# A change to a kernel

A Trainium2 kernel in Tile. Each change is traced through the code before it is run; then its result is given, and at the end why.

## The inputs

From the reference program:

~~~python
D_MODEL = 1024
BATCH = 1
SEQ = 1024
DEPTH = 2
DEC_BATCH = 8
DEC_SEQ = 1
PAST_LEN = 8192
PAGE_SIZE = 128
N_CONV_LAYERS = (DEPTH + 1) // 2
N_SSM_LAYERS = DEPTH // 2
CONV_WIDTH = 31
EXPAND = 2
D_INNER = EXPAND * D_MODEL
HEAD_DIM_SSM = 64
N_HEADS_SSM = D_INNER // HEAD_DIM_SSM
N_GROUPS_SSM = 8
HEADS_PER_GROUP = N_HEADS_SSM // N_GROUPS_SSM
D_STATE = 128
SSM_CONV_WIDTH = 4
SSM_CONV_DIM = D_INNER + 2 * N_GROUPS_SSM * D_STATE
SSM_IN_DIM = D_INNER + SSM_CONV_DIM + N_HEADS_SSM
CHUNK = 128
D_FF = ((8 * D_MODEL // 3 + 255) // 256) * 256
PLE_DIM = 256
EPS = 1e-6
kernel_name = "hybrid_conformer_mamba2_decode_step"
~~~

The reference program's inputs, by name, type and shape:

~~~text
x_prompt: float32 [1, 1024, 1024]
x_sample: float32 [8, 1, 1024]
p_prompt: float32 [2, 1, 1024, 256]
p_sample: float32 [2, 8, 1, 256]
state_conv_mixer: float32 [1, 8, 30, 1024]
state_ssm: float32 [1, 8, 32, 64, 128]
state_ssm_conv: float32 [1, 8, 3, 4096]
g_mix: float32 [2, 1024]
g_ffn: float32 [2, 1024]
g_ple: float32 [2, 1024]
g_final: float32 [1024]
cv_w_pw1: float32 [1, 1024, 2048]
cv_b_pw1: float32 [1, 2048]
cv_w_dw: float32 [1, 31, 1024]
cv_b_dw: float32 [1, 1024]
cv_ln_g: float32 [1, 1024]
cv_ln_b: float32 [1, 1024]
cv_w_pw2: float32 [1, 1024, 1024]
cv_b_pw2: float32 [1, 1024]
ssm_w_in: float32 [1, 1024, 6176]
ssm_w_conv: float32 [1, 4, 4096]
ssm_b_conv: float32 [1, 4096]
ssm_dt_bias: float32 [1, 32]
ssm_a_log: float32 [1, 32]
ssm_d: float32 [1, 32]
ssm_norm_g: float32 [1, 2048]
ssm_w_out: float32 [1, 2048, 1024]
ffn_w_gate: float32 [2, 1024, 2816]
ffn_w_up: float32 [2, 1024, 2816]
ffn_w_down: float32 [2, 2816, 1024]
ple_w_proj: float32 [2, 256, 1024]
ple_w_gate: float32 [2, 1024, 1024]
~~~

## The kernel

This version passes the check below. Parts that the changes do not touch are left out, as marked.

~~~python
from contextlib import ExitStack
from itertools import chain
import concourse.bass as bass
import concourse.tile as tile
from concourse import mybir
from concourse._compat import with_exitstack
F32 = mybir.dt.float32
F32R = mybir.dt.float32r
AF = mybir.ActivationFunctionType
ALU = mybir.AluOpType
AX = mybir.AxisListType
PSUM = bass.MemoryType.PSUM
DRAM = bass.MemoryType.DRAM
P = 128
D = 1024
KT = D // P
SEQ = 1024
NS = 8
T = SEQ + NS
DFF = 2816
CW = 31
NH = 32
# ... lines 23 to 28 stand in the diff
NF = DFF // P
FF_CHUNKS = (4, 4, 4, 4, 3, 3)
EPS = 1e-6
TAPPED = ()
SCALED_LATER = (0, 1, 2)
FILL = (2, 4, 4)
BANDS = (1, 2, 3)
WEB = 6
LOWG = ()
BANDED = tuple(m for m in range(KT) if m not in TAPPED)
VEC = {}
def _vec(name, n):
    VEC[name] = (sum(v[1] for v in VEC.values()), n)
for _name, _n in (("g_mix", 16), ("g_ffn", 16), ("g_ple", 16), ("g_final", 8), ("b_pw1", 16),
                  ("b_dw", 8), ("ln_g", 8), ("ln_b", 8), ("b_pw2", 8),
# ... lines 44 to 47 left out
def trunk_kernel(ctx: ExitStack, tc: tile.TileContext, I, O):
    nc = tc.nc
    V, S, G, TE = nc.vector, nc.scalar, nc.gpsimd, nc.tensor
    const = ctx.enter_context(tc.tile_pool(name="const", bufs=1))
    wp = ctx.enter_context(tc.tile_pool(name="wp", bufs=2))
    up = ctx.enter_context(tc.tile_pool(name="up", bufs=1, side="right"))
    dram = ctx.enter_context(tc.tile_pool(name="scr", bufs=1, space=DRAM))
    proj_d = [dram.tile([KT, P, T], F32, name=f"proj{i}") for i in range(2)]
    h_d = [dram.tile([KT, P, T], F32, name=f"h_d{i}") for i in range(2)]
    hid_d = [[dram.tile([P, T], F32, name=f"hid{i}_{f}") for f in range(NF)] for i in range(2)]
    r_d = dram.tile([KT, P, T], F32, name="r_d")
    y_d = [dram.tile([P, SEQ], F32, name=f"y_d{k}") for k in range(16)]
    ac_d = dram.tile([256 * P], F32, name="ac_d")
    bc_d = [dram.tile([NS * 256], F32, name=f"bc_d{g}") for g in range(NG)]
    vec = const.tile([P, NVEC], F32, name="vec")
    ident = const.tile([P, P], F32, name="ident")
    umask = const.tile([P, P], F32, name="umask")
    far = const.tile([P, P], F32, name="far")
    lraw = const.tile([P, P], F32, name="lraw")
    ones = const.tile([P, P], F32, name="ones")
    mean = const.tile([P, P], F32, name="mean")
    eps = const.tile([P, 1], F32, name="eps")
    V.memset(ones, 1.0)
    V.memset(mean, 1.0 / D)
# ... lines 72 to 77 stand in the diff
        nc.sync.dma_start(out=ident, in_=I["ident"])
        nc.sync.dma_start(out=umask, in_=I["umask"])
        nc.sync.dma_start(out=lraw, in_=I["lmask"])
        S.activation(out=far, in_=lraw, func=AF.Copy, scale=1e30)
    def col(name, i, n=1):
        o = VEC[name][0] + i
        return vec[:, o:o + n]
    def phases(t):
        v = t.rearrange("p (o c) -> p o c", c=PH)
        return v[:, :, :P], v[:, :, P]
    def as32(t):
        return t.bitcast(F32)
    def split(raw, hi, lo, scale=None, eng=V):
        if scale is None:
            S.activation(out=hi, in_=raw, func=AF.Copy)
            eng.tensor_tensor(out=lo, in0=raw, in1=as32(hi), op=ALU.subtract)
        else:
            S.activation(out=hi, in_=raw, func=AF.Copy, scale=scale)
            V.scalar_tensor_tensor(out=lo, in0=raw, scalar=scale, in1=as32(hi), op0=ALU.mult, op1=ALU.subtract)
    def slab(src, n, extra=None, bufs=2):
        raw = wp.tile([P, 1024], F32, name="wraw", tag="wraw")
        if extra is None:
            hi = wp.tile([P, 1024], F32R, name="whi", tag="whi")
            lo = wp.tile([P, 1024], F32R, name="wlo", tag="wlo")
        else:
            hi = extra.tile([P, 1024], F32R, name="xhi", tag="xhi", bufs=bufs)
            lo = extra.tile([P, 1024], F32R, name="xlo", tag="xlo", bufs=bufs)
        nc.sync.dma_start(out=raw[:, :n], in_=src)
        split(raw[:, :n], hi[:, :n], lo[:, :n])
        return hi[:, :n], lo[:, :n]
# ... lines 108 to 111 left out
    def product(out, w, m, xs, o, n):
        wh, wl = w
        k = len(xs)
        for i, (xh, xl) in enumerate(xs):
            mm3(out, wh[:, i, m:m + P], wl[:, i, m:m + P], xh[:, o:o + n], xl[:, o:o + n], i == 0, i == k - 1)
    def kview(w, k):
        return tuple(a.rearrange("p (k m) -> p k m", k=k) for a in w)
    queue = []
    def later(k, fn):
        queue.append([k, fn])
# ... lines 122 to 129 left out
    def behind(ins, *others):
        for x in others:
            tc.add_manual_dep(ins.ins, x.ins.name,
                              mybir.DependencyInfo(mybir.DependencyClass.NoSync, mybir.DependencyReason.DATA))
        return ins
    npool = []
    stats = []
    def open_norms(pool):
        npool[:] = [pool]
        stats[:] = [pool.tile([P, T], F32, name=f"stat{i}") for i in range(3)]
    class Norm:
        def __init__(self, ps):
            self.ps = ps
            self.acc = stats[0]
            stats[1], stats[2] = stats[2], stats[1]
            self.rstd = stats[1]
            self.seen = set()
            self.tail = None
        def add(self, x, o, n, eng=G, square=None):
            if square is not None:
                if o not in self.seen:
                    self.seen.add(o)
                    return square.tensor_tensor(out=self.acc[:, o:o + n], in0=x, in1=x, op=ALU.mult)
                sq = npool[0].tile([P, 384], F32, name="sq", tag="sq", bufs=2)
                square.tensor_tensor(out=sq[:, :n], in0=x, in1=x, op=ALU.mult)
            elif o not in self.seen:
                self.seen.add(o)
                return S.activation(out=self.acc[:, o:o + n], in_=x, func=AF.Square)
            else:
                sq = npool[0].tile([P, 384], F32, name="sq", tag="sq", bufs=2)
                self.squared = S.activation(out=sq[:, :n], in_=x, func=AF.Square)
            return eng.tensor_tensor(out=self.acc[:, o:o + n], in0=self.acc[:, o:o + n], in1=sq[:, :n], op=ALU.add)
        def add_last(self, x, n):
            sq = npool[0].tile([P, 384], F32, name="sq", tag="sq", bufs=2)
            S.activation(out=sq[:, :n], in_=x, func=AF.Square)
            self.tail = sq[:, :n]
        def finish(self, o, n):
            st = self.ps.tile([P, 512], F32, name="st", tag="st", bufs=1)
            TE.matmul(st[:, :n], lhsT=mean, rhs=self.acc[:, o:o + n], start=True, stop=self.tail is None)
            if self.tail is not None:
                TE.matmul(st[:, :n], lhsT=mean, rhs=self.tail, start=False, stop=True)
                self.tail = None
            r = self.rstd[:, o:o + n]
            root = S.activation(out=r, in_=st[:, :n], func=AF.Sqrt, bias=eps)
            return root, V.reciprocal(out=r, in_=r)
    def utile(k, dtype=F32R):
        return up.tile([P, T], dtype, name="u", tag="ua" if k < 4 else "ub", bufs=KT)
    U = [(utile(k), utile(k)) for k in range(KT)]
    def scaled_split(x, g, rstd, u, o, n, eng=V):
        uh, ul = u
        t = npool[0].tile([P, 384], F32, name="un", tag="un", bufs=2)
        V.scalar_tensor_tensor(out=t[:, :n], in0=x[:, o:o + n], scalar=g, in1=rstd[:, o:o + n],
                               op0=ALU.mult, op1=ALU.mult)
        split(t[:, :n], uh[:, o:o + n], ul[:, o:o + n], eng=eng)
    def ple_load(i, pt, stage, blocks=BLK, ks=(0, 1)):
        for o, n in blocks:
            for k in ks:
                raw = stage(k, o, n)
                nc.sync.dma_start(out=raw, in_=I["p"][i, k, :, o:o + n])
                split(raw, pt[k][0][:, o:o + n], pt[k][1][:, o:o + n])
    def ple_products(pool, ps, i, pt, tag, halves=(0, 1), w=None):
        for s in halves:
            w = w or kview(slab(I["w_proj"][i, s], 1024), 2)
            for mm in range(4):
                m = 4 * s + mm
                stg = pool.tile([P, T], F32, name="pstg", tag=tag, bufs=3 if tag == "v" else 2)
                for o, n in BLK:
                    a = ps.tile([P, 512], F32, name="a", tag="mm")
                    product(a[:, :n], w, mm * P, pt, o, n)
                    S.activation(out=stg[:, o:o + n], in_=a[:, :n], func=AF.Copy)
                nc.scalar.dma_start(out=proj_d[i][m], in_=stg)
                yield
            w = None
    OPS = ("B11", "B21", "T2", "T1", "T3", "T4", "B22")
    class Entry:
        def __init__(self, i, ps, xe):
            self.i, self.ps, self.xe = i, ps, xe
            self.rest = ExitStack()
            self.np = self.rest.enter_context(tc.tile_pool(name=f"fn{i}", bufs=1, side="right", reuse_waits="tile"))
            hb = self.rest.enter_context(tc.tile_pool(name=f"fb{i}", bufs=1, side="right", reuse_waits="tile"))
            self.tp = self.rest.enter_context(tc.tile_pool(name=f"ft{i}", bufs=1, side="right", reuse_waits="tile"))
            self.first = ExitStack()
            ha = self.first.enter_context(tc.tile_pool(name=f"fa{i}", bufs=1, side="right", reuse_waits="tile"))
            self.h = [[p.tile([P, HT], F32, name=f"h{x}{m}") for m in range(KT)] for x, p in (("b", hb), ("a", ha))][::-1]
            self.rstd = [None, None]
            self.acc = [None, None]
            self.X = [{}, {}]
        def add(self, j, m, b):
            i = self.i
            o = QT * b
            x = self.h[j][m][:, o:o + QT]
# ... lines 221 to 234 stand in the diff
                TE.matmul(st[:, :QT], lhsT=mean, rhs=self.acc[j][:, o:o + QT], start=True, stop=True)
                r = self.rstd[j][:, o:o + QT]
                S.activation(out=r, in_=st[:, :QT], func=AF.Sqrt, bias=eps)
                V.reciprocal(out=r, in_=r)
        def slot(self, j, op, x):
            if j == 0 and op != "T4":
                return self.xe.tile([P, T], F32R, name=f"x{op}{x}", tag="xe", bufs=12)
            if j == 0:
                tag = "ua"
            else:
                tag = "ua" if op in ("B11", "B21", "T2") else "ub"
            return up.tile([P, T], F32R, name=f"x{op}{x}", tag=tag, bufs=KT)
        def prepare(self, j):
            i, h, r = self.i, self.h[j], self.rstd[j]
            def scaled(name, k0):
                t = self.tp.tile([P, 4, HT], F32, name=name)
                for k in range(4):
                    V.scalar_tensor_tensor(out=t[:, k], in0=h[k0 + k], scalar=col("g_ffn", 8 * i + k0 + k), in1=r,
                                           op0=ALU.mult, op1=ALU.mult)
                return t[:, :, :QT], t[:, :, QT:]
            def operand(op, src):
                hi, lo = (self.slot(j, op, x).rearrange("p (k t) -> p k t", k=4) for x in "hl")
                split(src, hi, lo)
                self.X[j][op] = hi, lo
            b11, b12 = scaled("b1", 0)
            operand("B11", b11)
            b21, b22 = scaled("b2", 4)
            operand("B21", b21)
            V.tensor_tensor(out=b11, in0=b12, in1=b11, op=ALU.subtract)
            t2 = self.tp.tile([P, 4, QT], F32, name="t2")
            V.tensor_tensor(out=t2, in0=b22, in1=b11, op=ALU.subtract)
            operand("T2", t2)
            operand("T1", b11)
            V.tensor_tensor(out=b12, in0=b22, in1=b12, op=ALU.subtract)
            operand("T3", b12)
            V.tensor_tensor(out=b21, in0=b21, in1=t2, op=ALU.subtract)
            operand("T4", b21)
            operand("B22", b22)
    STEPS7 = (("A", "A11", "B11"), ("B", "A12", "B21"), ("A", "S2", "T2"), ("C", "S1", "T1"),
              ("A", "S3", "T3"), ("A", "A22", "T4"), ("C", "S4", "B22"))
    def gate_up(i, entry, ps):
        with ExitStack() as stack:
            def sub(name):
                return stack.enter_context(tc.tile_pool(name=f"{name}{i}", bufs=1, reuse_waits="tile"))
            def weights(f, pool):
                rg = wp.tile([P, 1024], F32, name="wraw", tag="wraw")
                ru = wp.tile([P, 1024], F32, name="wraw", tag="wraw")
                nc.sync.dma_start(out=rg, in_=I["w_gate"][i, f])
                nc.sync.dma_start(out=ru, in_=I["w_up"][i, f])
                W = {}
                def put(names, src, p, tag):
                    n = 512 * len(names)
                    hi, lo = (p.tile([P, n], F32R, name=f"{tag}{x}", tag=f"{tag}{x}") for x in "hl")
                    split(src, hi, lo)
                    for q, name in enumerate(names):
                        W[name] = tuple(t[:, 512 * q:512 * q + 512].rearrange("p (k m) -> p k m", k=4) for t in (hi, lo))
                hi, lo = wp.tile([P, 1024], F32R, name="whi", tag="whi"), wp.tile([P, 1024], F32R, name="wlo", tag="wlo")
                split(rg, hi, lo)
                for q, name in enumerate(("A11", "A12")):
                    W[name] = tuple(t[:, 512 * q:512 * q + 512].rearrange("p (k m) -> p k m", k=4) for t in (hi, lo))
# ... lines 295 to 298 left out
                V.tensor_tensor(out=s2, in0=s1, in1=rg[:, :512], op=ALU.subtract)
                put(("S2", "S1"), sa, pool, "wa")
                V.tensor_tensor(out=s3, in0=rg[:, :512], in1=ru[:, :512], op=ALU.subtract)
                V.tensor_tensor(out=s4, in0=rg[:, 512:], in1=s2, op=ALU.subtract)
# ... lines 303 to 305 left out
            def units(us):
                state = [dict() for _ in us]
                for bank_, a, x in STEPS7:
                    for (f, j, W), d in zip(us, state):
                        if bank_ not in d:
                            d[bank_] = ps.tile([P, 512], F32, name=f"p{bank_}", tag="mm")[:, :QT]
# ... lines 312 to 316 left out
                        xh, xl = entry.X[j][x]
# ... lines 318 to 321 left out
            def evict(f, j, d, a):
                pool = small[j % len(small)]
                def e(name):
                    return pool.tile([P, QT], F32, name=name)
# ... lines 326 to 328 left out
                elif a == "A12":
                    s = d["s1"] = e("s1")
                    V.tensor_tensor(out=s, in0=d["B"], in1=d["p1"], op=ALU.add)
                    S.activation(out=s, in_=s, func=AF.Silu)
# ... lines 333 to 339 left out
                elif a == "A22":
                    d["hid"] = pool.tile([P, HT], F32, name="hid")
                    V.tensor_tensor(out=d["hid"][:, :QT], in0=d["A"], in1=d["s1"], op=ALU.mult)
                elif a == "S4":
                    s = d["u2"]
                    V.tensor_tensor(out=s, in0=d["C"], in1=s, op=ALU.add)
                    S.activation(out=s, in_=s, func=AF.Silu)
                    V.tensor_tensor(out=d["hid"][:, QT:], in0=s, in1=d["u3"], op=ALU.mult)
                    nc.sync.dma_start(out=hid_d[i][f][:, HT * j:HT * j + HT], in_=d["hid"])
# ... lines 349 to 351 left out
            entry.finish(1)
            entry.prepare(1)
            units([(0, 0, W)])
            units([(0, 1, W)])
            entry.rest.close()
            pools.append(sub("gb"))
            small.append(sub("gf"))
# ... lines 359 to 361 left out
    def ffn(i, entry, ps, xs):
        gate_up(i, entry, ps)
        xs.close()
        hs = ExitStack()
        open_norms(hs.enter_context(tc.tile_pool(name=f"np{i}f", bufs=1, side="right", reuse_waits="tile")))
        hpool = hs.enter_context(tc.tile_pool(name=f"hp{i}f", bufs=1, side="right", reuse_waits="tile"))
        h = [hpool.tile([P, T], F32, name=f"h{m}") for m in range(KT)]
        with tc.tile_pool(name=f"ffn{i}", bufs=2, reuse_waits="tile") as pool:
            starts = [sum(FF_CHUNKS[:c]) for c in range(len(FF_CHUNKS))]
            last = len(FF_CHUNKS) - 1
            def hidden(c):
                out = []
                for f in range(starts[c], starts[c] + FF_CHUNKS[c]):
                    raw = pool.tile([P, T], F32, name="hraw", tag="hraw")
                    nc.sync.dma_start(out=raw, in_=hid_d[i][f])
                    hl = [pool.tile([P, T], F32R, name="hh", tag="hh", bufs=6) if c == last else
                          up.tile([P, T], F32R, name="hh", tag="ub" if c % 2 else "ua", bufs=KT) for _ in "hl"]
                    split(raw, *hl)
                    out.append(tuple(hl))
                return out
            def down(c, s, extra=None):
                k = FF_CHUNKS[c]
                o0 = starts[c] * P * D + s * P * k * 256
                src = I["w_down"][i, o0:o0 + P * k * 256].rearrange("(p x) -> p x", p=P)
                return kview(slab(src, k * 256, extra), k)
            def add_down(w, mm, m, hid, o, n):
                a = ps.tile([P, 512], F32, name="a", tag="mm")
                product(a[:, :n], w, mm * P, hid, o, n)
# ... lines 390 to 392 left out
            for m in range(KT):
                nc.sync.dma_start(out=h[m], in_=h_d[i][m])
            for c in range(last):
                for s in range(4):
                    w = down(c, s)
                    for mm in range(2):
                        for o, n in BLK:
                            add_down(w, mm, 2 * s + mm, hid, o, n)
# ... lines 401 to 404 left out
            with tc.tile_pool(name=f"ffx{i}", bufs=2, reuse_waits="tile") as xp:
                norm = Norm(ps)
                ws = []
                for o, n in BLK:
                    for m in range(KT):
                        if o == 0 and m % 2 == 0:
                            ws.append(down(last, m // 2, xp if m >= 4 else None))
                        add_down(ws[m // 2], m % 2, m, hid, o, n)
                        norm.add(h[m][:, o:o + n], o, n)
                        split(h[m][:, o:o + n], u[m][0][:, o:o + n], u[m][1][:, o:o + n],
                              scale=col("g_ple", 8 * i + m))
                    later(4, lambda o=o, n=n: norm.finish(o, n))
        return h, hs, u, norm.rstd
    def grouped(xp, weight, emit, after, cut=4):
        for ms in (range(cut), range(cut, KT)):
            ws = {}
            for o, n in BLK:
                for m in ms:
                    if o == 0:
                        ws[m] = kview(slab(weight(m), 1024, xp if m - ms[0] >= 2 else None, len(ms) - 2), KT)
                    emit(m, ws[m], o, n)
# ... lines 426 to 428 left out
    def ple(i, h, nu, rstd2, ps, after):
        with tc.tile_pool(name=f"pleg{i}", bufs=2, reuse_waits="tile") as pool:
            norm = Norm(ps)
            def emit(m, w, o, n):
                pj = pool.tile([P, 384], F32, name="pj", tag="pj", bufs=3)
                nc.sync.dma_start(out=pj[:, :n], in_=proj_d[i][m, :, o:o + n])
                a = ps.tile([P, 512], F32, name="a", tag="mm")
                product(a[:, :n], w, 0, nu, o, n)
# ... lines 437 to 441 left out
                if o != BLK[-1][0] or m < KT - 1:
                    norm.add(h[m][:, o:o + n], o, n, V)
                else:
                    behind(S.activation(out=warm[:, :1], in_=warm[:, 1:], func=AF.Sqrt), x, norm.squared)
                    norm.add_last(h[m][:, o:o + n], n)
            def done(o, n):
                def run():
                    norm.finish(o, n)
                    after(norm.rstd, o, n)
                later(1, run)
            grouped(pool, lambda m: I["w_pgate"][i, m], emit, done, 2)
    l1a = None
    ps0 = ExitStack()
    ps = ps0.enter_context(tc.tile_pool(name="ps0", bufs=7, space=PSUM, reuse_waits="tile"))
    hp = ExitStack()
    open_norms(hp.enter_context(tc.tile_pool(name="np0", bufs=1, side="right", reuse_waits="tile")))
    hpool = hp.enter_context(tc.tile_pool(name="hp0", bufs=1, side="right", reuse_waits="tile"))
    h = [hpool.tile([P, T], F32, name=f"h{m}") for m in range(KT)]
    with tc.tile_pool(name="l0", bufs=2, reuse_waits="tile") as pool:
        norm = Norm(ps)
        def load_x(o, n):
            for m in range(KT):
                nc.sync.dma_start(out=h[m][:, o:o + n], in_=I["x"][m, :, o:o + n])
# ... lines 465 to 467 left out
        def ready(b):
            o, n = BLK[b]
            for m in range(KT):
                if b in SCALED_LATER:
                    split(h[m][:, o:o + n], U[m][0][:, o:o + n], U[m][1][:, o:o + n], scale=col("g_mix", m))
                else:
                    scaled_split(h[m], col("g_mix", m), norm.rstd, U[m], o, n)
        def pw1_weights(m):
            return [kview(slab(I["w_pw1"][i], 1024), KT) for i in (m, m + KT)]
        with tc.tile_pool(name="ple0", bufs=2, reuse_waits="tile") as pp:
            pt = [(pp.tile([P, T], F32R, name="ph", tag="ph"), pp.tile([P, T], F32R, name="pl", tag="pl"))
                  for _ in range(2)]
            praw = [pp.tile([P, T], F32, name="praw", tag="praw") for _ in range(2)]
            w0 = [wp.tile([P, 1024], F32, name="wraw", tag="wraw")] + \
                [pp.tile([P, 1024], F32R, name=f"w{x}", bufs=1) for x in "hl"]
            for k in range(2):
                hf = slice(512 * k, 512 * k + 512)
                nc.sync.dma_start(out=w0[0][:, hf], in_=I["w_proj"][0, 0, :, hf])
                split(*(t[:, hf] for t in w0))
                ple_load(0, pt, lambda k, o, n: praw[k][:, o:o + n], BLK[:1], (k,))
            ple_load(0, pt, lambda k, o, n: praw[k][:, o:o + n], BLK[1:])
            nc.sync.dma_start(out=vec, in_=I["vec"])
            load_x(*BLK[0])
            w1 = pw1_weights(0)
            for b in BLK[1:]:
                load_x(*b)
            for _ in ple_products(pp, ps, 0, pt, "pstg", (0,), kview(w0[1:], 2)):
                pass
            squares(*BLK[0])
            if 0 not in SCALED_LATER:
                norm.finish(*BLK[0])
            ready(0)
        cs = pool.tile([P, T], F32, name="cs", tag="cs", bufs=1)
# ... lines 501 to 504 left out
        with tc.tile_pool(name="conv", bufs=2, reuse_waits="tile") as cp:
            def pw1(m, out, w=None):
                wa, wg = w or pw1_weights(m)
                v = cp.tile([P, T], F32, name="v", tag="v", bufs=3)
                out.append(v)
                for i, (o, n) in enumerate(BLK):
                    a = ps.tile([P, 512], F32, name="a", tag="mm")
                    product(a[:, :n], wa, 0, U, o, n)
                    b = ps.tile([P, 512], F32, name="b", tag="mm")
                    product(b[:, :n], wg, 0, U, o, n)
                    if i in SCALED_LATER:
                        r = norm.rstd[:, o:o + n]
# ... lines 517 to 523 left out
                    S.activation(out=g[:, :n], in_=s[:, :n], func=AF.Sigmoid, bias=col("b_pw1", KT + m))
                    V.scalar_tensor_tensor(out=v[:, o:o + n], in0=t[:, :n], scalar=col("b_pw1", m), in1=g[:, :n],
                                           op0=ALU.add, op1=ALU.mult)
                    yield
                S.activation(out=st[:, m, :, CW - 1], in_=phases(v)[1], func=AF.Copy)
            def conv(m, v):
                vo = phases(v)[0]
                V.tensor_copy(out=vlast[:, m].rearrange("p (b o) -> p o b", o=8), in_=vo[:, :, P - 4:P])
                c = h[m]
                cv, c8 = phases(c)
                taps(m, vo, cv)
                if m not in TAPPED:
                    bands(m, c)
                pr = cp.tile([P, NS, CW], F32, name="pr", tag="pr", bufs=1)
                wv = col("w_dw", CW * m, CW).unsqueeze(1).broadcast_to([P, NS, CW])
                V.tensor_tensor(out=pr, in0=st[:, m], in1=wv, op=ALU.mult)
                V.tensor_reduce(out=c8, in_=pr, axis=AX.X, op=ALU.add)
                V.tensor_scalar(out=c8, in0=c8, scalar1=col("b_dw", m), scalar2=None, op0=ALU.add)
# ... lines 542 to 548 stand in the diff
            def taps(m, vo, cv):
                S.activation(out=cv, in_=vo, func=AF.Identity, scale=col("w_dw", CW * m + CW - 1), bias=col("b_dw", m))
                for d in range(1, CW):
                    e, f = divmod(d, 8)
                    w = col("w_dw", CW * m + CW - 1 - d)
                    parts = []
                    if e not in BANDS or m in TAPPED:
                        parts.append((cv[:, f:, e:], vo[:, :8 - f, :P - e]))
                    if f and (e + 1 not in BANDS or m in TAPPED):
                        parts.append((cv[:, :f, e + 1:], vo[:, 8 - f:, :P - e - 1]))
                    for dst, src in parts:
                        V.scalar_tensor_tensor(out=dst, in0=src, scalar=w, in1=dst, op0=ALU.mult, op1=ALU.add)
            def load_raw(m, v):
                vo = phases(v)[0]
                raw = cp.tile([P, 8, P + 4], F32, name="craw", tag="craw")
                G.memset(raw[:, :, 0:4], 0.0)
                craw[m] = raw, [nc.sync.dma_start(out=raw[:, g, 4:], in_=vo[16 * g:16 * g + 16]) for g in range(8)]
            craw = {}
            def bands(m, c):
                raw = craw[m][0]
                nb = len(BANDS)
                hb = cp.tile([P, 64 * nb], F32, name="hb", tag="hb")
                nc.sync.dma_start(out=hb, in_=I["w_band"][m])
                back = cp.tile([P, 8, P], F32, name="back", tag="back")
                for q in range(2):
                    acc = ps.tile([P, 4, P], F32, name="cacc", tag="mm")
                    for j in range(4):
                        g = 4 * q + j
                        we = cp.tile([P, nb, P], F32, name="we", tag="we", bufs=WEB)
                        hv = hb[:, 8 * nb * g:8 * nb * (g + 1)].rearrange("p (e o) -> p e o", e=nb)
                        V.tensor_tensor(out=we.rearrange("p e (c o) -> p e c o", o=8), in0=cm,
                                        in1=hv.unsqueeze(2).broadcast_to([P, nb, 16, 8]), op=ALU.mult)
                        for i, e in enumerate(BANDS):
                            TE.matmul(acc[:, j], lhsT=we[:, i], rhs=raw[:, g, 4 - e:132 - e],
                                      start=i == 0, stop=i == nb - 1)
                    co = cp.tile([P, 4, P], F32, name="co", tag="co")
                    S.activation(out=co, in_=acc, func=AF.Copy)
                    for j in range(4):
                        g = 4 * q + j
                        x = nc.sync.dma_start(out=back[16 * g:16 * g + 16], in_=co[:, j])
# ... lines 589 to 594 stand in the diff
                norm.finish(*BLK[0])
            for b in (1, 2):
                squares(*BLK[b])
                if b in SCALED_LATER:
                    ready(b)
                    next(it)
                    norm.finish(*BLK[b])
                else:
                    next(it)
                    norm.finish(*BLK[b])
                    ready(b)
            nc.sync.dma_start(out=st, in_=I["conv_state"])
            nc.sync.dma_start(out=cmask, in_=I["cmask"])
            for _ in it:
                pass
            load_consts()
            load_raw(0, vs[0])
            for m in range(KT):
                if m + 1 < KT:
                    for _ in pw1(m + 1, vs):
                        pass
                    load_raw(m + 1, vs[m + 1])
                if m == KT - 1:
                    for i in (1, 0):
# ... lines 619 to 704 stand in the diff
        for m in range(KT):
            scaled_split(h[m], col("g_mix", 8 + m), rstd, U[m], o, n, LO[BLK.index((o, n))][m])
            nc.sync.dma_start(out=r_d[m, :, o:o + n], in_=h[m][:, o:o + n])
    l1 = ExitStack()
    pa = l1.enter_context(tc.tile_pool(name="l1a", bufs=1, reuse_waits="tile"))
    def new_raw():
        raw = pa.tile([P, 3 + T], F32, name="raw", tag="raw", bufs=2)
        G.memset(raw[:, 0:3], 0.0)
        return raw
    raws = [new_raw(), new_raw()]
    cst = pa.tile([P, 32, NS, 4], F32, name="cst")
    ncp = pa.tile([P, 32, 3], F32, name="ncp")
    xs_all = pa.tile([P, 32, NS], F32, name="xs_all")
    zs_all = pa.tile([P, 16, NS], F32, name="zs_all")
# ... lines 719 to 722 left out
    nc.sync.dma_start(out=cst, in_=I["ssm_conv_state"])
    nc.sync.dma_start(out=rows, in_=I["rows"])
    def bank(tag, bufs=1):
        return ps.tile([P, 512], F32, name=tag, tag=tag, bufs=bufs)
# ... lines 727 to 741 left out
    def in_proj(w, dst, sample, func, off=0):
        for o, n in BLKP:
            a = bank("mm", mm_bufs[0])
            product(a[:, :n], w, 0, U, o, n)
            by_token(dst[:, off:off + T], a, o, n, func)
            if o == BLKP[-1][0]:
                G.tensor_copy(out=sample, in_=dst[:, off + SEQ:off + T])
            tick()
            yield
    def win(i):
        return kview(slab(I["w_in"][i], 1024), KT)
    ple(0, h, U, rstd, ps, after0)
    its = [in_proj(win(16 + ct), raw, cst[:, ct, :, 3], AF.Copy, 3) for ct, raw in zip((16, 24), raws)]
    for it in its:
        for _ in range(2):
            next(it)
    flush()
    for it in its:
        for _ in it:
            pass
    ps0.close()
    hp.close()
    with tc.tile_pool(name="ps1", bufs=1, space=PSUM, reuse_waits="tile") as ps, \
            tc.tile_pool(name="l1b", bufs=2, reuse_waits="tile") as pool:
# ... lines 766 to 773 left out
        for tag, shape, n in (("bf", [512], 3), ("cf", [512], 3), ("btok", [512], 3), ("ztok", [4, 256], 4),
# ... lines 775 to 777 left out
                              ("zf", [T], 1)):
            pool.tile([P] + shape, F32, name="order", tag=tag, bufs=n)
        def decays():
# ... lines 781 to 785 left out
            ab, e, w1, ln, a_t = v9(t1, 0), v9(t1, 1), v9(t1, 2), v9(t2, 0), v9(t2, 1)
# ... lines 787 to 790 left out
            nc.sync.dma_start(out=wr, in_=I["w_dt"])
            nc.sync.dma_start(out=e2, in_=I["e2"])
            nc.sync.dma_start(out=t3[:NH, P:2 * P], in_=I["m32"])
            split(wr, wh, wl)
            dT = pool.tile([P, T], F32, name="dTt", tag="zf", bufs=1)
            for o, n in BLKP:
                pdt = bank("mm", 3)
                for k in range(KT):
                    wk = slice(k * NH, (k + 1) * NH)
                    mm3(pdt[:NH, :n], wh[:, wk], wl[:, wk], U[k][0][:, o:o + n], U[k][1][:, o:o + n],
# ... lines 801 to 812 left out
            S.activation(out=e, in_=ab, func=AF.Exp, scale=-1.0)
            V.tensor_scalar(out=w1, in0=e, scalar1=1.0, scalar2=None, op0=ALU.add)
            S.activation(out=ln, in_=w1, func=AF.Ln)
            V.tensor_scalar(out=ab, in0=w1, scalar1=-1.0, scalar2=None, op0=ALU.add)
            V.tensor_tensor(out=e, in0=e, in1=ab, op=ALU.subtract)
            V.reciprocal(out=w1, in_=w1)
            V.tensor_tensor(out=e, in0=e, in1=w1, op=ALU.mult)
            V.tensor_tensor(out=ln, in0=ln, in1=e, op=ALU.add)
            V.scalar_tensor_tensor(out=dt, in0=dt, scalar=0.0, in1=ln, op0=ALU.max, op1=ALU.add)
# ... lines 822 to 825 left out
            for lhs, dst in ((umask, ea), (lraw, dtd), (ones, cd)):
# ... lines 827 to 829 left out
                if dst is ea:
                    S.activation(out=nac.rearrange("p c h -> p (c h)"), in_=b[:, :256], func=AF.Copy, scale=-1.0)
# ... lines 832 to 851 left out
        def xbc_tile(ct, w, raw=None):
            if raw is None:
                raw = new_raw()
                for _ in in_proj(w, raw, cst[:, ct, :, 3], AF.Copy, 3):
                    pass
            G.tensor_copy(out=ncp[:, ct], in_=raw[:, SEQ:SEQ + 3])
            tag = "xf" if ct < 16 else ("bf" if ct < 24 else "cf")
            out = []
            for hf in range(2):
                d = pool.tile([P, 512], F32, name=tag, tag=tag, bufs=2 if ct < 16 else 3)
                o = 512 * hf
                S.activation(out=d, in_=raw[:, 3 + o:515 + o], func=AF.Identity, scale=col("w_conv", 4 * ct + 3),
                             bias=col("b_conv", ct))
                for j in (2, 1, 0):
                    V.scalar_tensor_tensor(out=d, in0=raw[:, j + o:j + o + 512], scalar=col("w_conv", 4 * ct + j),
                                           in1=d, op0=ALU.mult, op1=ALU.add)
                S.activation(out=d, in_=d, func=AF.Silu)
                out.append(d)
            pr = pool.tile([P, NS, 4], F32, name="spr", tag="spr")
            V.tensor_tensor(out=pr, in0=cst[:, ct],
                            in1=col("w_conv", 4 * ct, 4).unsqueeze(1).broadcast_to([P, NS, 4]), op=ALU.mult)
            s8 = pool.tile([P, NS], F32, name="s8", tag="s8")
            V.tensor_reduce(out=s8, in_=pr, axis=AX.X, op=ALU.add)
            S.activation(out=xs_all[:, ct], in_=s8, func=AF.Silu, bias=col("b_conv", ct))
            return out
        def z_tile(zt, w):
            z = pool.tile([P, T], F32, name="zf", tag="zf", bufs=1)
            for _ in in_proj(w, z, zs_all[:, zt], AF.Silu):
# ... lines 880 to 889 left out
        grp = [dict() for _ in range(NG)]
        def xbc_group(g):
            d = grp[g]
            def b_():
                d["bf"] = bf = xbc_tile(16 + g, *(weights() if g else (None, raws[0])))
                d["btok"] = []
                for hf in range(2):
                    t = pool.tile([P, 4, P], F32, name="btok", tag="btok", bufs=3)
                    later(2, lambda hf=hf, t=t: to_tokens(bf[hf], t, 0))
                    d["btok"].append(t)
# ... lines 900 to 1027 left out
        def sample_norm(g0, g1):
# ... lines 1029 to 1037 left out
            def finish():
                b = bank("cb")
                TE.matmul(b[:, :8 * n], lhsT=ones, rhs=t2.rearrange("p a b -> p (a b)"), start=True, stop=True)
                S.activation(out=r, in_=b[:, :8 * n].rearrange("p (a b) -> p a b", a=n), func=AF.Copy)
                r2 = r.rearrange("p (a i) b -> p a i b", i=2)
                q = t2[:, :n // 2]
                V.tensor_tensor(out=q, in0=r2[:, :, 0], in1=r2[:, :, 1], op=ALU.add)
                S.activation(out=q, in_=q, func=AF.Sqrt, bias=eps, scale=1.0 / 256)
                V.reciprocal(out=q, in_=q)
                V.tensor_tensor(out=t.rearrange("p (a i) b -> p a i b", i=2),
                                in0=t.rearrange("p (a i) b -> p a i b", i=2),
                                in1=q.unsqueeze(2).broadcast_to([P, n // 2, 2, NS]), op=ALU.mult)
                V.tensor_tensor(out=ysm[:, sl], in0=t, in1=hb(col("norm_g", 2 * g0, n), n, NS), op=ALU.mult)
# ... lines 1051 to 1128 left out
    with tc.tile_pool(name="ps2", bufs=7, space=PSUM, reuse_waits="tile") as ps:
        mm_bufs[0] = 7
        xs = ExitStack()
        xe = xs.enter_context(tc.tile_pool(name="xe1", bufs=1, side="right", reuse_waits="tile"))
        C = [tuple(xe.tile([P, T], F32R, name="c", tag="xe", bufs=12) for _ in "hl") for k in range(4)]
        for _ in w_out(2, load_y(2, C, staging, ysm)):
            pass
        ys = load_y(3, U[:4], staging, ysm)
        entry = Entry(1, ps, xe)
# ... lines 1138 to 1154 left out
        h, hp, u, rstd = ffn(1, entry, ps, xs)
        out = ctx.enter_context(tc.tile_pool(name="out", bufs=1)).tile([P, KT, BLK[-1][1]], F32, name="out")
        def after1(rstd, o, n):
            for m in range(KT):
                hx, g, r = h[m][:, o:o + n], col("g_final", m), rstd[:, o:o + n]
# ... lines 1160 to 1213 left out
    a["w_pw2"] = mtiles(f["cv_w_pw2"][0])
# ... lines 1215 to 1253 left out
def kernel(**inputs):
# ... lines 1255 to 1260 left out
    arrays, I, O = {}, {}, {}
    for name, a in _layout(inputs).items():
        arrays[f"in_{name}"] = a
        I[name] = nc.dram_tensor(f"in_{name}", a.shape, _mybir.dt.from_np(a.dtype), kind="ExternalInput").ap()
    for name, shape in _OUT_SHAPES.items():
        O[name] = nc.dram_tensor(f"out_{name}", shape, _mybir.dt.from_np(np.dtype("float32")), kind="ExternalOutput").ap()
# ... lines 1267 to 1281 left out
~~~

## The check

Each version is built for the chip and then run in the instruction-level simulator with its race detector on. The run must end, and the outputs must be finite and agree with the reference within bounds. A version can fail by a data race, a semaphore race, a deadlock, NaN or inf, wrong values, a read of memory that it has not written, or a refusal by the build. The simulator fills memory that was never written with NaN and refuses most reads of bytes that still belong to an earlier tile. Tile gives a tile its slot at its first write; tiles of one tag take their slots in the order in which the code first writes them, while other ready work may be reordered; a deadlock over slots is found when the kernel is built. The race detector takes semaphore waits and drains, with what follows from them, as order. Queue order serves between TensorE's matmuls and transposes, except in the row-tile case below; on another engine it does not order a compute instruction's write after an earlier compute instruction's read, whatever the distance. It also counts as data races, when nothing orders them, two engines on one PSUM bank and 32-partition quadrant, reads included; two matmuls from different row tiles of one tiling mode into one bank and quadrant; and two Pool instructions in which different Q7 cores both read or both write the same 16 partitions, the cores being counted from each operand's start partition. A wait on an engine's compute instruction covers its earlier compute instructions. Most reads of SBUF or PSUM bytes last written under another tensor's name are refused, padding included.

## Change 1, to the kernel above

~~~diff
--- before.py
+++ after.py
@@ -23,6 +23,7 @@
 NG = 8
 PH = SEQ // 8 + 1
 BLK = ((0, 344), (344, 344), (688, 344))
+BLQ = tuple((T // 4 * b, T // 4) for b in range(4))
 BLKP = ((0, 388), (388, 386), (774, 258))
 HT = T // 2
 QT = T // 4
@@ -72,6 +73,7 @@
     V.memset(eps, EPS)
     warm = const.tile([P, 2], F32, name="warm")
     V.memset(warm, 1.0)
+    acc0 = const.tile([P, HT], F32, name="acc0")
     half = const.tile([P, 4], F32, name="half")
     V.memset(half, -0.5)
     def load_consts():
@@ -221,14 +223,17 @@
             nc.sync.dma_start(out=h_d[i][m, :, HT * j + o:HT * j + o + QT], in_=x)
             if self.acc[j] is None:
                 self.acc[j] = self.np.tile([P, HT], F32, name="acc", tag="acc")
-                self.rstd[j] = self.np.tile([P, HT], F32, name="rstd", tag="rstd", bufs=2)
+            self.square(self.acc[j][:, o:o + QT], x, m, self.np)
+        @staticmethod
+        def square(acc, x, m, pool):
             if m == 0:
-                S.activation(out=self.acc[j][:, o:o + QT], in_=x, func=AF.Square)
+                S.activation(out=acc, in_=x, func=AF.Square)
                 return
-            sq = self.np.tile([P, QT], F32, name="sq", tag="sq", bufs=2)
+            sq = pool.tile([P, QT], F32, name="sq", tag="sq", bufs=2)
             S.activation(out=sq, in_=x, func=AF.Square)
-            G.tensor_tensor(out=self.acc[j][:, o:o + QT], in0=self.acc[j][:, o:o + QT], in1=sq, op=ALU.add)
+            G.tensor_tensor(out=acc, in0=acc, in1=sq, op=ALU.add)
         def finish(self, j):
+            self.rstd[j] = self.np.tile([P, HT], F32, name="rstd", tag="rstd", bufs=2)
             for b in range(2):
                 o = QT * b
                 st = self.ps.tile([P, 512], F32, name="st", tag="st", bufs=1)
@@ -542,7 +547,7 @@
                 if m == 0:
                     S.activation(out=cs, in_=c, func=AF.Copy)
                 elif m == KT - 1:
-                    for o, n in BLK:
+                    for o, n in BLQ:
                         V.tensor_tensor(out=cs[:, o:o + n], in0=cs[:, o:o + n], in1=c[:, o:o + n], op=ALU.add)
                 else:
                     V.tensor_tensor(out=cs, in0=cs, in1=c, op=ALU.add)
@@ -589,6 +594,11 @@
                         if m == KT - 2 and q == 1:
                             behind(x, *craw[KT - 1][1])
                 V.tensor_tensor(out=phases(c)[0], in0=phases(c)[0], in1=back, op=ALU.add)
+            class Lent:
+                pool = cp
+                def tile(self, *args, **kw):
+                    return self.pool.tile(*args, **kw)
+            lent = Lent()
             vs = []
             it = pw1(0, vs, w1)
             if 0 in SCALED_LATER:
@@ -619,86 +629,97 @@
                         praw = [utile(0, F32) for _ in range(2)]
                         ple_load(i, U[4 + 2 * i:6 + 2 * i], lambda k, o, n: praw[k][:, o:o + n])
                     U[:4] = [(utile(0), utile(0)) for _ in range(4)]
-                    it = chain(ple_products(cp, ps, 1, U[6:], "v"), ple_products(cp, ps, 0, U[4:6], "v", (1,)))
+                    it = chain(ple_products(lent, ps, 1, U[6:], "v"), ple_products(lent, ps, 0, U[4:6], "v", (1,)))
                     for _ in range(FILL[0]):
                         next(it)
                 conv(m, vs[m])
             nc.sync.dma_start(out=O["conv_p"], in_=vlast)
             nc.sync.dma_start(out=O["conv_s"], in_=st)
+        with tc.tile_pool(name="lnw", bufs=1, reuse_waits="tile") as lp:
+            lent.pool = lp
             ln = Norm(ps)
             for _ in range(FILL[1]):
                 next(it)
             mus = []
-            for o, n in BLK:
+            for o, n in BLQ:
                 mu = ps.tile([P, 512], F32, name="mu", tag="mm")
                 TE.matmul(mu[:, :n], lhsT=mean, rhs=cs[:, o:o + n], start=True, stop=True)
                 mus.append(mu)
-            def center(b, m):
-                o, n = BLK[b]
-                cx = h[m][:, o:o + n]
-                return V.tensor_tensor(out=cx, in0=cx, in1=mus[b][:, :n], op=ALU.subtract)
-            def square(b, m):
-                o, n = BLK[b]
-                return ln.add(h[m][:, o:o + n], o, n, V if b == 0 else G, None if b == 0 else G)
-            def finish(b, root_behind=(), recip_behind=()):
-                root, recip = ln.finish(*BLK[b])
-                behind(root, *root_behind)
-                behind(recip, *recip_behind)
+            def center(b):
+                o, n = BLQ[b]
+                for m in range(KT):
+                    cx = h[m][:, o:o + n]
+                    V.tensor_tensor(out=cx, in0=cx, in1=mus[b][:, :n], op=ALU.subtract)
+                    ln.add(cx, o, n, G)
+            def finish(b):
+                root, recip = ln.finish(*BLQ[b])
                 behind(S.activation(out=warm[:, :1], in_=warm[:, 1:], func=AF.Silu), root)
-                return root, recip
-            def apply(b, m):
-                o, n = BLK[b]
-                t = npool[0].tile([P, 384], F32, name="un", tag="un", bufs=2)
-                x = V.tensor_tensor(out=t[:, :n], in0=h[m][:, o:o + n], in1=ln.rstd[:, o:o + n], op=ALU.mult)
-                s = pool.tile([P, 384], F32, name="s", tag="s")
-                y = S.activation(out=s[:, :n], in_=t[:, :n], func=AF.Silu, bias=col("ln_b", m), scale=col("ln_g", m))
-                V.tensor_copy(out=U[m][0][:, o:o + n], in_=s[:, :n])
-                z = V.tensor_tensor(out=U[m][1][:, o:o + n], in0=s[:, :n], in1=as32(U[m][0][:, o:o + n]), op=ALU.subtract)
-                return x, y, z
-            for m in range(KT):
-                center(0, m)
-                x = square(0, m)
-            for m in range(4):
-                behind(center(1, m), x)
-                square(1, m)
-            for _ in range(FILL[2]):
+            def apply(b):
+                o, n = BLQ[b]
+                for m in range(KT):
+                    t = lp.tile([P, QT], F32, name="lt", tag="lt", bufs=4)
+                    V.tensor_tensor(out=t, in0=h[m][:, o:o + n], in1=ln.rstd[:, o:o + n], op=ALU.mult)
+                    S.activation(out=t, in_=t, func=AF.Silu, bias=col("ln_b", m), scale=col("ln_g", m))
+                    split(t, U[m][0][:, o:o + n], U[m][1][:, o:o + n])
+            def pw2_first(m, w, b):
+                o, n = BLQ[b]
+                x = lp.tile([P, QT], F32, name="rx", tag="rx", bufs=4)
+                nc.sync.dma_start(out=x, in_=I["x"][m, :, o:o + n])
+                a = ps.tile([P, 512], F32, name="a", tag="mm")
+                product(a[:, :n], w, 0, U, o, n)
+                V.scalar_tensor_tensor(out=x, in0=a[:, :n], scalar=col("b_pw2", m), in1=x, op0=ALU.add, op1=ALU.add)
+                nc.sync.dma_start(out=h_d[0][m, :, o:o + n], in_=x)
+                Entry.square(acc0[:, o:o + n], x, m, lp)
+            def pw2_weights(m, extra):
+                return kview(slab(I["w_pw2"][m], 1024, lp if extra else None, 4), KT)
+            center(0)
+            for _ in range(2):
                 next(it)
-            root, recip = finish(0)
+            ws = [pw2_weights(m, False) for m in range(2)]
+            center(1)
+            finish(0)
             for _ in it:
                 pass
-            for m in range(KT):
-                x, y, z = apply(0, m)
-            for m in range(4, KT):
-                behind(center(1, m), recip)
-                square(1, m)
-            for m in range(KT):
-                behind(center(2, m), x)
-                square(2, m)
-            for b in (1, 2):
-                finish(b, (y,), (z,))
-                for m in range(KT):
-                    x, y, z = apply(b, m)
+            apply(0)
+            for m in range(6):
+                if m >= 2:
+                    ws.append(pw2_weights(m, True))
+                pw2_first(m, ws[m], 0)
+            finish(1)
+            apply(1)
+            center(2)
+            for m in range(6):
+                pw2_first(m, ws[m], 1)
+            finish(2)
+            center(3)
+            apply(2)
+            finish(3)
+            for m in (6, 7):
+                w = pw2_weights(m, False)
+                for b in range(2):
+                    pw2_first(m, w, b)
+            apply(3)
     hp.close()
     xs = ExitStack()
     entry = Entry(0, ps, xs.enter_context(tc.tile_pool(name="xe0", bufs=1, reuse_waits="tile")))
-    for j in range(2):
+    entry.acc[0] = acc0
+    for m in range(KT):
+        nc.sync.dma_start(out=entry.h[0][m], in_=h_d[0][m, :, :HT])
+    for m in range(KT):
+        nc.sync.dma_start(out=entry.h[1][m], in_=I["x"][m, :, HT:])
+    for m in range(KT):
+        w = kview(slab(I["w_pw2"][m], 1024), KT)
         for b in range(2):
-            for m in range(KT):
-                o = QT * b
-                nc.sync.dma_start(out=entry.h[j][m][:, o:o + QT], in_=I["x"][m, :, HT * j + o:HT * j + o + QT])
-        for m in range(KT):
-            w = kview(slab(I["w_pw2"][m], 1024), KT)
-            for b in range(2):
-                o = QT * b
-                a = ps.tile([P, 512], F32, name="a", tag="mm")
-                product(a[:, :QT], w, 0, U, HT * j + o, QT)
-                hx = entry.h[j][m][:, o:o + QT]
-                V.scalar_tensor_tensor(out=hx, in0=a[:, :QT], scalar=col("b_pw2", m), in1=hx, op0=ALU.add, op1=ALU.add)
-                entry.add(j, m, b)
-            if j == 1 and m == 1:
-                entry.finish(0)
-                entry.prepare(0)
-                entry.first.close()
+            o = QT * b
+            a = ps.tile([P, 512], F32, name="a", tag="mm")
+            product(a[:, :QT], w, 0, U, HT + o, QT)
+            hx = entry.h[1][m][:, o:o + QT]
+            V.scalar_tensor_tensor(out=hx, in0=a[:, :QT], scalar=col("b_pw2", m), in1=hx, op0=ALU.add, op1=ALU.add)
+            entry.add(1, m, b)
+        if m == 1:
+            entry.finish(0)
+            entry.prepare(0)
+            entry.first.close()
     h, hp, U, rstd = ffn(0, entry, ps, xs)
     LO = ((V, G) * 4,) * 3
     def after0(rstd, o, n):
~~~

### Trace

1. Hunks in order.
 - Constants: `BLQ` is added. T = 1032, so it is (0,258), (258,258), (516,258), (774,258).
 - Const pool: `acc0`, [P,516] F32, is added.
 - `Entry.add`: squaring moves to a static `square(acc, x, m, pool)`. The `rstd` tile moves into `finish`.
 - `conv`, m = 7: the last add into `cs` runs over `BLQ` instead of `BLK`.
 - `Lent`: an object that forwards `tile` to `cp` and later to `lp`. Both `ple_products` generators take it.
 - LayerNorm region: new pool `lnw`, four `mus` banks of tag "mm", new `center`, `finish`, `apply`, `pw2_first` and `pw2_weights`. The first-half pw2 products move here. They touch `U`, `wp` tags `wraw`/`whi`/`wlo`, `lp` tags `v`, `lt`, `rx`, `sq`, `xhi`, `xlo`, and DRAM `h_d[0]`.
 - After `hp.close()`: `entry.h[0]` is loaded from `h_d[0]`, and only the second half goes through `entry.add`.

2. Ranges. Does `BLQ` cover `cs` and `h`? 4 × 258 = 1032 = T, and the last block ends at 774 + 258 = 1032. `HT` is 516, so blocks 0 and 1 are exactly the first half, matching `h_d[0][m, :, :HT]` and `acc0[:, o:o + n]` with o = 0 and 258. Closed.

3. `Lent`. Does `pool = cp` in a class body resolve? `cp` is a local of the enclosing function, so the body reads it; `lent.pool = lp` then shadows it on the instance. The generator calls `pool.tile(... tag=tag, bufs=3)` for tag "v", which is forwarded. The two tiles of `FILL[0]` = 2 live in `cp`, later ones in `lp`. Each pstg tile is created and finished inside one trip, before the `yield`, so none crosses the pool change.

4. PSUM. `ps0` has `bufs=7` for "mm", and "st" has one: 8 banks. Four `mus` stay live until `center(3)`, which leaves three "mm" banks for ple and pw2 products. Each product bank is freed by one evacuation (a Copy or a V add). The subtractions of `center(2)` and `center(3)` read only `h` and `mus`, so the `mus` banks do not depend on a later product. Shapes of 258 columns fit 512 fp32. Closed.

5. `acc0` and `h_d`. Who writes first? `square` with m = 0 writes `acc0[:, o:o+n]` by an activation before any add, for both o = 0 (`pw2_first(0, ws[0], 0)`) and o = 258. `finish(0)` of `Entry` reads it through `self.acc[0]`. `rstd[0]` is allocated in `finish`. All sixteen pieces of `h_d[0]` columns 0 to 515 are stored (m = 0..5 for both b, then 6 and 7) before the loads in code order. Closed.

6. Generator trips. The first generator, layer 1, has two halves of four trips: 8 yields. The second, layer 0 with halves (1,), has 4. Nexts run: `FILL[0]` = 2, then `FILL[1]` = 4, then `for _ in range(2)`: total 8. The first generator stands at its eighth yield. The slab of the second, `w = w or kview(slab(I["w_proj"][i, s], 1024), 2)`, is not yet called.

7. The line after those trips is `ws = [pw2_weights(m, False) for m in range(2)]`. With `extra` None, `slab` takes `hi = wp.tile(... tag="whi")` and `lo` of tag "wlo". `wp` is `bufs=2` and no `bufs` is given, so two slots each. The order of "whi" first writes is: A = w_proj[1,0], B = w_proj[1,1], C = ws[0], D = ws[1], then E = w_proj[0,1] when `for _ in it: pass` resumes the generator. C takes A's slot and D takes B's, since those are free once layer 1's products are done. E can get a slot only when C or D is released.

8. When are C and D released? Their readers are `pw2_first(m, ws[m], 0)` and `pw2_first(m, ws[m], 1)` for m = 0 and 1. Both come after E in the code. Could those readers run ahead of E, since other ready work may be reordered? `product(a[:, :n], w, 0, U, o, n)` loops over all eight entries of `U`, so it needs `U[4]` and `U[5]` as written by `apply(0)`.

9. Does `apply(0)` depend on E? E's products use `pt` = `U[4:6]`, passed in `ple_products(lent, ps, 0, U[4:6], "v", (1,))`. The slice holds the same tile tuples; only `U[:4]` is rebound to fresh tiles. `product(a[:, :n], w, mm * P, pt, o, n)` over `BLK` reads columns 0 to 1031 of `U[4]` and `U[5]`, which includes 0 to 257. `apply(0)` writes `U[m][0][:, 0:258]` by `split` for m = 4 and 5. These writes follow the reads in the code, so they must wait for E's matmuls.

10. Following it through: E's split waits for a "whi" slot. The slot waits for the last reader of ws[0] or ws[1]. That reader waits for `apply(0)` on `U[4]`, `U[5]`. That write waits for E's matmuls, which wait for E's split. The loop is closed. Could either slab have gone elsewhere? For slabs `lp` is used only for `extra` true, that is m = 2 to 5; E always uses `wp`. Could E be written before C? Tiles of one tag are first written in code order, and C comes first. Nothing opens the loop.

11. The old text, for the count: its slab for E was taken during `for _ in it` with no held pw2 weights in `wp`, since pw2 weights came only after `hp.close()`. The hoisting is what adds the two holders.

12. Remaining places, briefly. `pw2_weights(m, True)` for m = 2..5 uses xhi/xlo with 4 buffers, four tiles: enough. For m = 6 and 7, `wp` slots of ws[0] and ws[1] are freed after b = 1. `lt` at 4 buffers and `rx` at 4 are each consumed within their own chain. The space total cannot be formed, as pool contents are partly left out.

13. Weighing. The slot cycle holds on every schedule: 2 slots, 2 holders whose readers depend on the third tile's readers through `U[4]` and `U[5]`. It would be found while the kernel is built, before any simulated value exists. No earlier build refusal follows from the printed lines. The forecast is a deadlock over the `whi`/`wlo` slots of `wp`.

Verdict before the run: it deadlocks (chance of passing: 4 in 100).

### Result

The version deadlocked.

~~~text
DeadlockException: Deadlock detected!
Tile rx_3316 (needed by I-3317, InstDMACopy from kernel.py::667) is waiting for a slot of tag 'rx' (without tag= or offset=, a tile's tag is its name) of pool 'lnw' (bufs=4); all of that tag's slots are held by rx_3172, rx_3202, rx_3240, rx_3278.
Tile whi_3023 (needed by I-3026, InstActivation from kernel.py::94) is waiting for a slot of tag 'whi' (without tag= or offset=, a tile's tag is its name) of pool 'wp' (bufs=2); all of that tag's slots are held by whi_2976, whi_2982.
Tile lt_3421 (needed by I-3422, InstTensorTensor from kernel.py::661) is waiting for a slot of tag 'lt' (without tag= or offset=, a tile's tag is its name) of pool 'lnw' (bufs=4); all of that tag's slots are held by lt_3152, lt_3157, lt_3411, lt_3416.
Tile wraw_3801 (needed by I-3804, InstDMACopy from kernel.py::107) is waiting for a slot of tag 'wraw' (without tag= or offset=, a tile's tag is its name) of pool 'wp' (bufs=2); all of that tag's slots are held by wraw_3022, wraw_3731.
If the tiles on a line above must be live at the same time, raise bufs= for their tag or give some of them another tag.
  line 1288, in kernel: with _tile.TileContext(nc, schedule_with_timeline_sim=True) as tc:
~~~

## Trying a fix

Steps 7 to 10 hold the fault: `whi_2976` and `whi_2982` are the two held pw2 slabs, `whi_3023` is the slab of w_proj[0,1] behind them. The `rx`, `lt` and `wraw` lines are stalls behind that ring. The repair must write that slab before the two holders.

~~~diff
--- before.py
+++ after.py
@@ -676,9 +676,9 @@
             for _ in range(2):
                 next(it)
-            ws = [pw2_weights(m, False) for m in range(2)]
             center(1)
             finish(0)
             for _ in it:
                 pass
+            ws = [pw2_weights(m, False) for m in range(2)]
             apply(0)
             for m in range(6):
~~~

The `whi` order becomes w_proj[1,0], w_proj[1,1], w_proj[0,1], ws[0], ws[1]. The third slab takes a slot freed by layer 1, and its matmuls free it again without any pw2 product, so `apply(0)` can run. Slabs 2 to 5 keep their four `xhi` slots; slabs 6 and 7 wait only for block 1 products. No tile is added, so space is unchanged. The remaining risk is a race or stale read that the build stop hid. Chance of passing: 85 in 100.

The patched version passed the check.

The run confirms that drawing `ws` after the generator breaks the ring; the patched version was not run on a chip. The patch cures the fault. It gives up holding the first two pw2 slabs ahead of layer 0's last products. "The repair must write that slab before the two holders" is too strong: one more slot for each of `whi` and `wlo`, if they fit, would also open this ring, since the third slab would then find a slot beside the two holders. No other printed place shows the slip.

## Why change 1 failed

The deciding rule, from the check's description, is that first writes within a tag follow the order of the code, so a later slab cannot pass two holders when two slots are all there are. Before the change the pw2 slabs were taken only after `hp.close()`, behind the last `ple_products` slab, so no holder in `wp` ahead of that slab waited for an overwrite of `U[4]` and `U[5]`.

On a chip. The build stops while the instructions are being ordered, so no program exists and nothing reaches a chip.

The trace in hindsight. Steps 7 to 10 decided it: the slab order, then the dependence through `U[4]` and `U[5]`. The result confirms both `whi` holders.

Step 4 is false in "Four `mus` stay live until `center(3)`, which leaves three". Each bank's last reader is its own `center(b)`, so after `center(0)` three stay live and after `center(1)` two, leaving four and five "mm" banks.

Step 10 is loose in "That reader waits for `apply(0)`": the last reader of a `ws` slab is `pw2_first(m, ws[m], 1)`, whose columns of `U` come from `apply(1)`. That call overwrites `U[4]` and `U[5]` too and waits for the same products, so the cycle stands. Step 8 makes the same slip when it lists both readers and then has the product need `U[4]` and `U[5]` "as written by `apply(0)`"; that holds only for the block 0 reader.

Step 11 is false in "its slab for E was taken during `for _ in it`". The old calls were 2 + 4 + 4 = 10 before that loop, so the ninth, inside `for _ in range(FILL[2])`, took it. Its point, that no pw2 slab was then held, stands.

Step 12 left the space total open; the patched version, which adds no tile, passed and so settles it.

To carry over. When weight slabs are hoisted above the draining of a generator that takes slabs of the same tag, count the slots and the yields already used, and check whether the hoisted slabs' readers need a buffer that the generator's remaining products still read.
